# A change to a kernel

A Trainium2 kernel in raw Bass. Each change is traced through the code before it is run; then its result is given, and at the end why.

## The inputs

From the reference program:

~~~python
D_MODEL = 1024
BATCH = 1
SEQ = 1024
DEPTH = 2
CHUNK = 64
N_MEM = 256
N_HEADS = 4
HEAD_DIM = 64
BRANCH_W = N_HEADS * HEAD_DIM
N_BRANCH = 4
Q_BLOCK = 128
ROPE_BASE = 10000.0
N_EXPERTS = 16
N_GROUPS = 4
EXPERTS_PER_GROUP = N_EXPERTS // N_GROUPS
TOP_K = 2
D_EXPERT = 512
DEEPNORM_ALPHA = (2.0 * DEPTH) ** 0.25
DEEPNORM_BETA = (8.0 * DEPTH) ** -0.25
LN_EPS = 1e-5
GN_EPS = 1e-6
MASK_VALUE = -1e30
FOX_FORGET_BIAS = 2.0
COL_SIZES = (
    BRANCH_W, BRANCH_W, BRANCH_W, N_HEADS,
    BRANCH_W, BRANCH_W, BRANCH_W, BRANCH_W,
    BRANCH_W, BRANCH_W, BRANCH_W, BRANCH_W,
    BRANCH_W,
    N_BRANCH * D_MODEL,
)
SPLIT_POINTS = tuple(int(v) for v in np.cumsum(COL_SIZES)[:-1])
N_IN = int(sum(COL_SIZES))
FOX_F_COL = 3 * BRANCH_W
kernel_name = 'hybrid_fox_retnet_hgrn2_mem_moe_deepnorm'
_drawn_inputs = setup_inputs
def setup_inputs(seed: int = 0) -> dict:
    key = jax.random.key(seed)
    ks = jax.random.split(key, 16)
    nrm = jax.random.normal
    f32 = jnp.float32
    x = nrm(ks[0], (BATCH, SEQ, D_MODEL), f32)
    mem = nrm(ks[1], (BATCH, N_MEM, D_MODEL), f32)
    w_in = nrm(ks[2], (DEPTH, D_MODEL, N_IN), f32) * D_MODEL ** -0.5
    b_in = 0.02 * nrm(ks[3], (DEPTH, N_IN), f32)
    b_in = b_in.at[:, FOX_F_COL:FOX_F_COL + N_HEADS].add(FOX_FORGET_BIAS)
    w_mem_kv = nrm(ks[4], (DEPTH, D_MODEL, 2 * BRANCH_W), f32) * D_MODEL ** -0.5
    hgrn_lb = 1.0 + 0.1 * nrm(ks[5], (DEPTH, BRANCH_W), f32)
    hgrn_norm_g = 1.0 + 0.1 * nrm(ks[6], (DEPTH, HEAD_DIM), f32)
    w_branch = nrm(ks[7], (DEPTH, N_BRANCH, BRANCH_W, D_MODEL), f32) * (BRANCH_W ** -0.5) * DEEPNORM_BETA
    w_out = nrm(ks[8], (DEPTH, D_MODEL, D_MODEL), f32) * (D_MODEL ** -0.5) * DEEPNORM_BETA
    ln_g = 1.0 + 0.1 * nrm(ks[9], (DEPTH, 2, D_MODEL), f32)
    ln_b = 0.02 * nrm(ks[10], (DEPTH, 2, D_MODEL), f32)
    w_router = nrm(ks[11], (D_MODEL, N_EXPERTS), f32) * D_MODEL ** -0.5
    b_router = 0.01 * nrm(ks[12], (N_EXPERTS,), f32)
    w_e_in = nrm(ks[13], (DEPTH, N_EXPERTS, D_MODEL, 2 * D_EXPERT), f32) * D_MODEL ** -0.5
    w_e_out = nrm(ks[14], (DEPTH, N_EXPERTS, D_EXPERT, D_MODEL), f32) * (D_EXPERT ** -0.5) * DEEPNORM_BETA
    return {'x': x, 'mem': mem, 'w_in': w_in, 'b_in': b_in, 'w_mem_kv': w_mem_kv,
            'hgrn_lb': hgrn_lb, 'hgrn_norm_g': hgrn_norm_g, 'w_branch': w_branch, 'w_out': w_out,
            'ln_g': ln_g, 'ln_b': ln_b, 'w_router': w_router, 'b_router': b_router,
            'w_e_in': w_e_in, 'w_e_out': w_e_out}
def setup_inputs(seed=0):
    import zlib
    import numpy as np
    out = dict(_drawn_inputs(seed))
    spreads = {}
    factors = {'hgrn_lb': 3.127}
    for name, (base, spread) in spreads.items():
        noise = np.random.default_rng([zlib.crc32(name.encode()), seed]).standard_normal(out[name].shape)
        drawn = base * np.exp(spread * noise) if base else spread * noise
        out[name] = __import__('jax').numpy.asarray(drawn.astype(out[name].dtype))
    for name, factor in factors.items():
        out[name] = (out[name] * factor).astype(out[name].dtype)
    return out
~~~

## The kernel

This version passes the check below. Parts that the changes do not touch are left out, as marked.

~~~python
from contextlib import ExitStack
import concourse.bass as bass
from concourse import mybir
# ... lines 4 to 9 stand in the diff
P = 128
LAYERS = 2
T = 1024
D = 1024
NT = T // P
KD = D // P
H = 4
HD = 64
BW = H * HD
NBR = 4
N_MEM = 256
MT = N_MEM // P
CH = 64
E = 16
# ... lines 24 to 27 left out
HALF = 512
ALPHA = (2.0 * LAYERS) ** 0.25
LN_EPS = 1e-5
# ... lines 31 to 36 stand in the diff
C_MQ = C_HF + 4 * BW
# ... lines 38 to 41 left out
UNITS = 18
GATE_U, OUT_U = 8, 16
# ... lines 44 to 52 left out
def trunk(nc, x, mem, w_in, b_in, w_mem_kv, hgrn_lb, hgrn_norm_g, w_branch, w_out, ln_g, ln_b,
          w_router, b_router, w_e_in, w_e_out, consts, chunk_mask, out):
    with ExitStack() as ctx:
        def sb(name, shape, dt=F32):
            return ctx.enter_context(nc.sbuf_tensor(name, shape, dt))
        def pb(name):
            return ctx.enter_context(nc.psum_tensor(name, [P, 2, HALF], F32))
        per = {}
        def sem(name, per_layer=0):
# ... lines 62 to 77 stand in the diff
        CO = sb("CO", [P, N_CONST])
        hmask = sb("hmask", [P, P], I32)
        bT = sb("bT", [P, 6 + NBR * KD])
        omlb = sb("omlb", [P, BW])
        ngain = sb("ngain", [P, HD])
        wr = sb("wr", [P, KD, E])
        brt = sb("brt", [P, E])
        ON = sb("ON", [P, 2, BW])
        ZF = sb("ZF", [P, 4, NT * H])
# ... lines 87 to 91 left out
        st = sb("st", [P, 32])
# ... lines 93 to 95 left out
        tabf = sb("tabf", [P, TILES + 2])
        PA, PB, PC, PD = pb("PA"), pb("PB"), pb("PC"), pb("PD")
        def co(name):
# ... lines 99 to 112 stand in the diff
        lnp = [XT[:, 0:D], XT[:, D:2 * D], RA[:, 5 * D:6 * D], RA[:, 7 * D:8 * D]]
        zeros = RA[:, 7 * D:8 * D]
        x2 = [OT[:, (4 + i) * D:(5 + i) * D] for i in range(4)]
        xres = [XT[:, (4 + i) * D:(5 + i) * D] for i in range(2)]
# ... lines 117 to 121 left out
        def flat(psum, n=2 * HALF):
            return psum[:, :, :].rearrange("p a b -> p (a b)")[:, 0:n]
        def heads(ap, n=H):
            return ap.rearrange("p (h d) -> p h d", h=n)
        def by_bank(psum, n, c0=0):
# ... lines 127 to 135 left out
        c_ld = sem("c_ld")
        x0_ld = sem("x0_ld")
# ... lines 138 to 144 left out
        nat_ld = [sem(f"nat_ld{i}") for i in range(NT + MT)]
        bt_tr = sem("bt_tr", 1)
        nat_tr = sem("nat_tr")
        nat_a = sem("nat_a")
        nat_v = sem("nat_v")
        mt_st = sem("mt_st")
        mt_ld = sem("mt_ld", 16)
# ... lines 152 to 159 stand in the diff
        pj_v = sem("pj_v", 40)
# ... lines 161 to 205 left out
        wbr_used = sem("wbr_used", KD)
# ... lines 207 to 212 stand in the diff
        o_mm = sem("o_mm", NT)
        o_rd = sem("o_rd", NT)
        o_var = sem("o_var", NT)
# ... lines 216 to 230 left out
        wei_ld = [sem(f"wei_ld{k}") for k in range(KD)]
# ... lines 232 to 239 left out
        y_st = sem("y_st")
# ... lines 241 to 251 stand in the diff
        @block.sync
        def _(sp):
            sp.dma_start(CO[:, :], consts).then_inc(c_ld, 16)
            for t in range(NT + MT):
                if t < NT:
                    sp.dma_start(RC[:, t * D:(t + 1) * D], x[0, t * P:(t + 1) * P, :]).then_inc(nat_ld[t], 16)
# ... lines 258 to 266 stand in the diff
                    slot = u % 2
                    sp.wait_ge(w_used, at(w_used, u + 1))
                    if u == 0:
                        c0, n, src = 0, 2 * BW, w_mem_kv
                    elif u in (1, 2, 3):
                        c0, n = {1: (C_FQ, 2 * BW), 2: (C_MQ, BW), 3: (C_FV, BW + H)}[u]
                        src = w_in
                    elif u < GATE_U:
                        c0, n, src = C_RQ + (u - 4) * HALF, HALF, w_in
# ... lines 276 to 282 stand in the diff
                load_unit(1)
                for u in range(2, GATE_U):
                    load_unit(u)
                sp.wait_ge(pj_v, at(pj_v, 40))
                sp.sem_inc(passed, 1)
                with sp.Fori(0, KD // 2) as dd:
                    for b in range(2):
# ... lines 290 to 296 stand in the diff
                        sp.dma_start(WBR[b], w_branch[l, :, :, bass.ds(d * P, P)].rearrange(
                            "n (j p) c -> p (n j) c", p=P)).then_inc(wbr_ld[b], 16)
                load_unit(OUT_U)
                load_unit(OUT_U + 1)
                sp.wait_ge(g_mm, at(g_mm, 64))
                for i, src in enumerate((ln_g, ln_b)):
                    sp.dma_start(lnp[i], src[l, 0:1, :].to_broadcast([P, D])).then_inc(lnp_ld, 16)
                sp.wait_ge(x0_ld, 16)
                for i in range(4):
                    sp.wait_ge(x2_st[i], at(x2_st[i], 16))
                    sp.sem_inc(passed, 1)
# ... lines 308 to 320 left out
                with sp.Fori(0, n_tiles) as i:
                    g = g0 + i
                    e = sp.value_load(tab[0:1, bass.ds(i, 1)], min_val=0, max_val=E - 1)
                    for k in range(KD):
                        sp.wait_ge(wei_used, g * KD + (k + 1))
                        sp.dma_start(WEI[:, k, :], w_e_in[l, e, k * P:(k + 1) * P, :]).then_inc(wei_ld[k], 16)
                    sp.wait_ge(row_tr, g + l + 1)
                    sp.dma_start(ROW, rows[bass.ds(i * P + P, P), :]).then_inc(row_ld, 16)
                    for k in range(KF):
                        sp.wait_ge(weo_used, g * KF + (k + 1))
# ... lines 331 to 345 stand in the diff
            pool.dma_start(WK[0:1, 2048:2048 + 2 * BW], hgrn_lb.rearrange("l (a c) -> a (l c)", a=1)
                           ).then_inc(lb_ld, 16)
            pool.wait_ge(lb_v, 2)
# ... lines 349 to 360 stand in the diff
                for a, c0, n in ((0, C_FQ, 4), (4, C_MQ, 2), (6, C_GATE, NBR * KD)):
                    pool.dma_start(b_rows[a:a + n, :], b_in[l, c0:c0 + n * P].rearrange("(c p) -> c p", p=P)
                                   ).then_inc(par_ld, 16)
                pool.dma_start(ngain[:, :], hgrn_norm_g[bass.ds(l, 1), :].to_broadcast([P, HD])).then_inc(par_ld, 16)
                pool.dma_start(omlb[:, :], keep_rate[bass.ds(l, 1), :].to_broadcast([P, BW])).then_inc(par_ld, 16)
# ... lines 366 to 390 left out
                for t in range(NT):
# ... lines 392 to 398 left out
                    if t == 2:
                        pool.wait_ge(ln2_ld, at(ln2_ld, 32))
# ... lines 401 to 405 left out
        def _(act):
            act.preload_act_table_set("natural_log_exp_and_others")
            act.wait_ge(lb_v, 1)
# ... lines 409 to 422 stand in the diff
                        act.drain()
# ... lines 424 to 440 stand in the diff
                    t, i = units[n]
# ... lines 442 to 447 left out
                    else:
                        act.wait_ge(pt_tr, at(pt_tr, n))
                        for h in range(H):
                            q = nc.scalar.activation(s[:, h * N_MEM:(h + 1) * N_MEM],
                                                     flat(PB)[:, perm(h) * N_MEM:(perm(h) + 1) * N_MEM], ACT.Exp,
                                                     bias=nm[:, n % 2, 4 + perm(h):5 + perm(h)], scale=QK_SCALE,
                                                     accum_out=rs[:, n % 4, h:h + 1])
                        q.then_inc(p_ok, 1)
                def copy_pt(n):
# ... lines 457 to 461 left out
                    nc.scalar.copy(WK[:, (2 + n % 2) * T:(2 + n % 2) * T + w], flat(PC, w)).then_inc(pt_cp, 1)
                def copy_ot(c, branch, t):
                    act.wait_ge(ot_tr, at(ot_tr, c + 1))
# ... lines 465 to 470 stand in the diff
                        copy_pt(n - 1)
# ... lines 472 to 474 left out
                act.wait_ge(pj_v, at(pj_v, 24))
                nc.scalar.activation(RN[:, :, 3 * BW:4 * BW], RN[:, :, 3 * BW:4 * BW], ACT.Silu).then_inc(r_sil, 1)
                act.preload_act_table_set("natural_log_exp_and_others")
                for t in range(NT):
                    act.wait_ge(r_tr, at(r_tr, t + 1))
                    nc.scalar.copy(WK[:, 1792:2304], PC[:, 0, :]).then_inc(r_qk, 1)
# ... lines 481 to 494 left out
                def decays(t):
# ... lines 496 to 498 left out
                    nc.scalar.activation(hdec[:, t % 2, :, :], PB[:, 1, BW:BW + 4].rearrange("p (a b) -> p a b", a=2),
                                         ACT.Exp).then_inc(h_e, 1)
                log_forget(0)
                decays(0)
                for t in range(NT):
# ... lines 504 to 506 left out
                    nc.scalar.copy(WK[:, 2304:3072], flat(PC, 768)).then_inc(h_tc, 1)
                    if t + 1 < NT:
# ... lines 509 to 514 stand in the diff
                    nc.scalar.activation(st[:, 8:12], st[:, 4:8], ACT.Ln)
                    act.drain()
                    nc.scalar.activation(st[:, 8:12], st[:, 8:12], ACT.Exp, scale=-0.5).then_inc(h_rstd, 1)
                copy_ot(4 * NT - 1, 2, NT - 1)
# ... lines 519 to 530 stand in the diff
                        act.wait_ge(o_var, at(o_var, t + 1))
                        nc.scalar.activation(st[:, 2:3], st[:, 1:2], ACT.Ln)
                        act.drain()
                        nc.scalar.activation(st[:, 2:3], st[:, 2:3], ACT.Exp, scale=-0.5).then_inc(o_rstd, 1)
                    if t >= 1:
                        act.wait_ge(x1_tr, at(x1_tr, t))
                        nc.scalar.copy(WK[:, 2048:3072], flat(PC)).then_inc(x1_cp, 1)
                act.wait_ge(rt_v, at(rt_v, 1))
                nc.scalar.activation(WK[:, 0:NT * E], WK[:, 0:NT * E], ACT.Exp).then_inc(rt_a, 1)
# ... lines 540 to 545 left out
                with act.Fori(0, n_tiles) as i:
                    g = g0 + i
                    act.wait_ge(wei_used, g * KD + 2 * KD)
                    nc.scalar.activation(WK[:, 0:FE], PA[:, 0, :], ACT.Silu).then_inc(hid_sil, 1)
                    act.wait_ge(row_tr, g + l + 2)
                    nc.scalar.copy(ROWT, flat(PC)).then_inc(row_cp, 1)
                    act.wait_ge(y_ev, g + 2)
                    act.dma_start(rows[bass.ds(i * P, P), :], WK[:, 2048:3072]).then_inc(y_st, 16)
                    act.sem_inc(passed, 1)
                act.preload_act_table_set("natural_log_exp_and_others")
                for t in range(NT + 2):
                    if t < NT:
                        act.wait_ge(f_var, at(f_var, t + 1))
# ... lines 559 to 573 stand in the diff
            v.memset(zeros, 0.0).then_inc(zero_ok, 1)
            for s, n in ((w_used, 2), (pv_mm, 1), (pt_tr, 1), (pt_cp, 1), (o_ev, 1), (ot_cp, 1),
                         (wbr_used, 2), (g_mul, 4), (g_sig, 4), (o_rd, 2), (wei_used, KD), (weo_used, KF),
                         (y_ev, 1), (y_st, 16), (y_used, 2), (x2_st[0], 16), (x2_st[1], 16), (x2_st[2], 16), (x2_st[3], 16), (hid_ok, 1)):
                v.sem_inc(s, n)
# ... lines 579 to 585 left out
            tt(lb[:, BW:2 * BW], lb[:, BW:2 * BW], WK[0:1, 2560:2560 + BW], ALU.subtract).then_inc(lb_v, 1)
# ... lines 587 to 592 left out
            v.drain()
# ... lines 594 to 626 stand in the diff
                    v.wait_ge(cb_mm, at(cb_mm, h + 1))
                    ts(cb[:, h, :], flat(PC), -1.0 / QK_SCALE, None, ALU.mult).then_inc(cb_cp, 1)
                units = att_units()
                N = len(units)
# ... lines 631 to 647 left out
                def normalize(n):
# ... lines 649 to 655 left out
                    else:
                        nc.vector.reciprocal(rs[:, n % 4, :], rs[:, n % 4, :])
                        v.drain()
# ... lines 659 to 664 stand in the diff
                            if t == NT - 1:
                                v.wait_ge(zero_st, 16)
                            evict_proj(24 + 2 * t, RN[:, t, 0:HALF], C_RQ)
# ... lines 668 to 739 left out
                for t in range(NT):
# ... lines 741 to 751 left out
                    v.sem_inc(passed, 1)
                    nc.vector.copy_predicated(paired(AT),
                                              hmask[:, :].unsqueeze(1).unsqueeze(1).to_broadcast([P, 2, 2, P]),
# ... lines 755 to 760 stand in the diff
                    ts(st[:, 4:8], st[:, 4:8], 1.0 / HD, GN_EPS, ALU.mult, ALU.add).then_inc(h_var, 1)
                    v.wait_ge(h_rstd, at(h_rstd, t + 1))
                    tt(paired(N1), by_bank(PD, HD, 2 * P), over4(st[:, 8:12]), ALU.mult)
# ... lines 764 to 767 left out
                acc, tmp = WK[:, 2048:2560], WK[:, 2560:3072]
# ... lines 769 to 774 stand in the diff
                        tt(acc if n == 0 else tmp, sg, up, ALU.mult).then_inc(g_mul, 1)
                        v.drain()
                        if n in (1, 2):
# ... lines 778 to 803 stand in the diff
                def te(i):
                    return WK[:, i * NT * E:(i + 1) * NT * E]
# ... lines 806 to 902 left out
                with v.Fori(0, n_tiles) as i:
                    g = g0 + i
                    v.wait_ge(hid_sil, g + 1)
                    tt(WK[:, 512:1024], WK[:, 0:512], PA[:, 1, :], ALU.mult).then_inc(hid_ok, 1)
                    v.wait_ge(hid_tr, g + 1)
                    nc.vector.tensor_copy(WK[:, 1024:1536], PD[:, 0, :]).then_inc(hid_cp, 1)
                    v.wait_ge(weo_used, g * KF + 2 * KF)
# ... lines 910 to 932 stand in the diff
        @block.tensor
        def _(pe):
            mm = nc.tensor.matmul
            def transposes(dst, src, n):
# ... lines 937 to 943 stand in the diff
                    pe.wait_ge(nat_a, t - 1)
                    pe.wait_ge(nat_v, t - 1)
                src = RC[:, t * D:(t + 1) * D] if t < NT else OT[:, (t - NT) * D:(t - NT + 1) * D]
# ... lines 947 to 956 stand in the diff
                    elif j >= 18:
                        pe.wait_ge(pj_v, at(pj_v, j - 17))
# ... lines 959 to 972 stand in the diff
                nc.tensor.transpose(PD[:, 0, 0:6 + NBR * KD], b_rows, ident[0:6 + NBR * KD, 0:6 + NBR * KD]
                                    ).then_inc(bt_tr, 1)
                for u, c0, n in ((1, 0, 4), (2, 4, 2)):
                    unit_loaded(u)
# ... lines 977 to 994 stand in the diff
                for t in range(NT):
                    q = nc.tensor.transpose(flat(PC)[0:H, t * P:(t + 1) * P], ZF[:, 0, t * H:(t + 1) * H], ident)
# ... lines 997 to 1009 left out
                N = len(units)
# ... lines 1011 to 1164 left out
                pe.wait_ge(ot_cp, at(ot_cp, 4 * NT + 1))
# ... lines 1166 to 1172 stand in the diff
                            tok = slice(half * HALF, (half + 1) * HALF)
# ... lines 1174 to 1181 stand in the diff
                            z.then_inc(g_mm, 1)
                        pe.drain().then_inc(w_used, 1)
                        pe.sem_inc(wbr_used, 1)
                pe.wait_ge(mix_ok, at(mix_ok, 16))
                pe.wait_ge(g_sig, at(g_sig, 64 + 4))
# ... lines 1187 to 1189 left out
                for t in range(NT + 2):
                    if t < NT:
                        if t >= 2:
# ... lines 1193 to 1200 stand in the diff
                    if t >= 2:
                        pe.wait_ge(x1_cp, at(x1_cp, t - 1))
                        for k in range(KD):
# ... lines 1204 to 1285 left out
_INS = ['x', 'mem', 'w_in', 'b_in', 'w_mem_kv', 'hgrn_lb', 'hgrn_norm_g', 'w_branch', 'w_out', 'ln_g', 'ln_b',
        'w_router', 'b_router', 'w_e_in', 'w_e_out']
def kernel(**inputs):
    import numpy as _np
# ... lines 1290 to 1296 stand in the diff
        arrays[f"in_{name}_dram"] = a
        args.append(nc.dram_tensor(f"in_{name}_dram", a.shape, _mybir.dt.from_np(a.dtype), kind="ExternalInput").ap())
# ... lines 1299 to 1302 left out
~~~

## The check

Each version is built for the chip and then run in the instruction-level simulator with its race detector on. The run must end, and the outputs must be finite and agree with the reference within bounds. A version can fail by a data race, a semaphore race, a deadlock, NaN or inf, wrong values, a read of memory that it has not written, or a refusal by the build. The simulator fills memory that was never written with NaN and refuses most reads of bytes that still belong to an earlier tile. The race detector takes semaphore waits and drains, with what follows from them, as order. Queue order serves between TensorE's matmuls and transposes, except in the row-tile case below; on another engine it does not order a compute instruction's write after an earlier compute instruction's read, whatever the distance. It also counts as data races, when nothing orders them, two engines on one PSUM bank and 32-partition quadrant, reads included; two matmuls from different row tiles of one tiling mode into one bank and quadrant; and two Pool instructions in which different Q7 cores both read or both write the same 16 partitions, the cores being counted from each operand's start partition. A wait on an engine's compute instruction covers its earlier compute instructions. Most reads of SBUF or PSUM bytes last written under another tensor's name are refused, padding included.

## Change 1, to the kernel above

~~~diff
--- before.py
+++ after.py
@@ -4,6 +4,7 @@
 F32 = mybir.dt.float32
 I32 = mybir.dt.int32
 U32 = mybir.dt.uint32
+F16 = mybir.dt.float16
 ALU = mybir.AluOpType
 ACT = mybir.ActivationFunctionType
 AX = mybir.AxisListType
@@ -31,6 +32,10 @@
 GN_EPS = 1e-6
 QK_SCALE = HD ** -0.5
 NEG = -1e30
+SX = 2.0 ** 4
+SW = 2.0 ** 10
+UN = 1.0 / (SX * SW)
+SPARE = 2
 C_FQ, C_FK, C_FV, C_FF = 0, BW, 2 * BW, 3 * BW
 C_RQ = 3 * BW + H
 C_HF = C_RQ + 4 * BW
@@ -62,16 +67,16 @@
             s = ctx.enter_context(nc.semaphore(name))
             per[name] = per_layer
             return s
-        def dram(name, shape):
-            return nc.dram_tensor(name, shape, F32, kind="Internal").ap()
-        mem_t = dram("mem_t", [P, KD * N_MEM])
+        def dram(name, shape, dt=F32):
+            return nc.dram_tensor(name, shape, dt, kind="Internal").ap()
+        mem_t = dram("mem_t", [P, 2 * KD * N_MEM], F16)
         rows = dram("rows", [TILES * P, D])
         keep_rate = dram("keep_rate", [LAYERS, BW])
         XT = sb("XT", [P, KD * T])
         OT = sb("OT", [P, 8 * T])
         RA = sb("RA", [P, 8 * T])
         RC = sb("RC", [P, 8 * T])
-        W = [sb(f"W{i}", [P, 8, HALF]) for i in range(2)]
+        W = [sb(f"W{i}", [P, 8 + SPARE, HALF]) for i in range(2)]
         WK = sb("WK", [P, 4096])
         BR = sb("BR", [P, N_NAT])
         MKV = sb("MKV", [P, 4, BW])
@@ -99,14 +104,16 @@
             a, b = CONST[name]
             return CO[:, a:b]
         ident = co("ident")
-        XTk = XT[:, :].rearrange("p (k t) -> p k t", k=KD)
+        XS = XT[:, :].bitcast(F16).rearrange("p (s k t) -> p s k t", s=2, k=KD)
+        WS = [w[:, :, :].rearrange("p k n -> p (k n)").bitcast(F16).rearrange("p (k s n) -> p k s n", s=2, n=HALF)
+              for w in W]
         OTk = OT[:, :].rearrange("p (c t) -> p c t", c=8)
-        memT = RA[:, 0:KD * N_MEM].rearrange("p (k m) -> p k m", k=KD)
+        memS = RA[:, 0:KD * N_MEM].bitcast(F16).rearrange("p (s k m) -> p s k m", s=2, k=KD)
         qkT = RC[:, 0:6 * T].rearrange("p (c t) -> p c t", c=6)
         FV = RC[:, 6 * T:8 * T].rearrange("p (t c) -> p t c", t=NT)
         RN = RA[:, :].rearrange("p (t c) -> p t c", t=NT)
         HN = RC[:, :].rearrange("p (t c) -> p t c", t=NT)
-        MIXT = RA[:, :].rearrange("p (k t) -> p k t", k=KD)
+        MIXS = RA[:, :].bitcast(F16).rearrange("p (s k t) -> p s k t", s=2, k=KD)
         X1 = RC[:, :].rearrange("p (t c) -> p t c", t=NT)
         cb = OT[:, 2 * T:6 * T].rearrange("p (h t) -> p h t", h=H)
         WBR = [BR[:, i * T:(i + 1) * T].rearrange("p (c m) -> p c m", c=8) for i in range(2)]
@@ -152,8 +159,12 @@
         ln2_ld = sem("ln2_ld", 2 * 16)
         x1a_ok = sem("x1a_ok", 1)
         x2_tr = sem("x2_tr", NT)
+        x2_hi = sem("x2_hi", NT)
         x2_cp = sem("x2_cp", NT)
+        misc_ld = sem("misc_ld")
         w_ld = [sem(f"w_ld{i}", UNITS // 2 * 64) for i in range(2)]
+        w_hi = sem("w_hi", UNITS * 8)
+        w_lo = sem("w_lo", UNITS * 8)
         w_used = sem("w_used", UNITS)
         pj = sem("pj", 56)
         pj_a = sem("pj_a", 16)
@@ -207,6 +218,8 @@
         g_mm = sem("g_mm", 64)
         g_sig = sem("g_sig", 64)
         g_mul = sem("g_mul", 64)
+        mix_f = sem("mix_f", 16)
+        mix_hi = sem("mix_hi", 16)
         mix_ok = sem("mix_ok", 16)
         lnp_ld = sem("lnp_ld", 2 * 16)
         xr_ld = [sem(f"xr_ld{i}", 4 * 16) for i in range(2)]
@@ -241,11 +254,17 @@
         y_ld = [sem(f"y_ld{i}", 8 * 16) for i in range(2)]
         y_used = sem("y_used", NT)
         f_var = sem("f_var", NT)
-        f_rstd = sem("f_rstd", NT)
+        f_ms = sem("f_ms", NT)
         f_nrm = sem("f_nrm", NT)
         f_x2 = sem("f_x2", NT)
         x2_st = [sem(f"x2_st{i}", 2 * 16) for i in range(4)]
         passed = sem("passed")
+        def in_part(part, t):
+            if t < NT:
+                return XS[:, part, :, t * P:(t + 1) * P]
+            return memS[:, part, :, (t - NT) * P:(t - NT + 1) * P]
+        def w_width(u):
+            return {2: BW, 3: BW + H}.get(u, HALF)
         def att_units():
             return [(t, i) for t in range(NT) for i in range(ATT)]
         block = ctx.enter_context(nc.Block())
@@ -258,9 +277,9 @@
                 else:
                     sp.dma_start(OT[:, (t - NT) * D:(t - NT + 1) * D], mem[0, (t - NT) * P:(t - NT + 1) * P, :]
                                  ).then_inc(nat_ld[t], 16)
-            sp.dma_start(hmask[:, :], chunk_mask).then_inc(c_ld, 16)
-            sp.dma_start(wr[:, :, :], w_router.rearrange("(k p) e -> p k e", p=P)).then_inc(c_ld, 16)
-            sp.dma_start(brt[:, :], b_router.unsqueeze(0).to_broadcast([P, E])).then_inc(c_ld, 16)
+            sp.dma_start(hmask[:, :], chunk_mask).then_inc(misc_ld, 16)
+            sp.dma_start(wr[:, :, :], w_router.rearrange("(k p) e -> p k e", p=P)).then_inc(misc_ld, 16)
+            sp.dma_start(brt[:, :], b_router.unsqueeze(0).to_broadcast([P, E])).then_inc(misc_ld, 16)
             with sp.Fori(0, LAYERS) as l:
                 at = lambda s, n: l * per[s.name] + n
                 def load_unit(u):
@@ -276,7 +295,7 @@
                     else:
                         c0, n, src = (u - OUT_U) * HALF, HALF, w_out
                     for q in range(4):
-                        sp.dma_start(W[slot][:, 2 * q:2 * q + 2, 0:n],
+                        sp.dma_start(W[slot][:, SPARE + 2 * q:SPARE + 2 * q + 2, 0:n],
                                      src[l, 256 * q:256 * q + 256, c0:c0 + n].rearrange("(k p) n -> p k n", p=P)
                                      ).then_inc(w_ld[slot], 16)
                 load_unit(0)
@@ -290,7 +309,7 @@
                         d = dd * 2 + b
                         sp.wait_ge(w_used, at(w_used, GATE_U + 1) + d)
                         for n in range(NBR):
-                            sp.dma_start(W[b][:, :, n * P:(n + 1) * P],
+                            sp.dma_start(W[b][:, SPARE:8 + SPARE, n * P:(n + 1) * P],
                                          w_in[l, :, bass.ds(C_GATE + n * D + d * P, P)].rearrange(
                                              "(k p) c -> p k c", p=P)).then_inc(w_ld[b], 16)
                         sp.wait_ge(wbr_used, at(wbr_used, 1) + d)
@@ -331,15 +350,13 @@
                         sp.dma_start(WEO[:, k, :], w_e_out[l, e, k * P:(k + 1) * P, :]).then_inc(weo_ld[k], 16)
                 sp.wait_ge(mt_st, 16)
                 sp.wait_ge(weo_used, (g0 + n_tiles) * KF + KF)
-                sp.dma_start(RA[:, 0:KD * N_MEM], mem_t).then_inc(mt_ld, 16)
+                sp.dma_start(RA[:, 0:KD * N_MEM].bitcast(F16), mem_t).then_inc(mt_ld, 16)
                 sp.sem_inc(passed, 1)
             for i in range(4):
                 sp.wait_ge(x2_st[i], LAYERS * per[x2_st[i].name] + 16)
         def gain(pool, l, t):
             pool.wait_ge(f_nrm, l * NT + t + 1)
             r = x2[t % 4]
-            nc.gpsimd.tensor_tensor(r, r, lnp[2], ALU.mult)
-            pool.drain()
             nc.gpsimd.tensor_tensor(r, r, lnp[3], ALU.add).then_inc(f_x2, 1)
         @block.gpsimd
         def _(pool):
@@ -349,12 +366,6 @@
             pool.dma_start(keep_rate.rearrange("l (a c) -> a (l c)", a=1), WK[0:1, 3072:3072 + 2 * BW]
                            ).then_inc(lb_st, 16)
             pool.wait_ge(lb_st, 16)
-            for t in (NT, NT + 1):
-                pool.wait_ge(nat_ld[t], 16)
-            pool.dma_start(out[0], x[0]).then_inc(x0_ld, 16)
-            pool.wait_ge(nat_a, NT + MT)
-            pool.wait_ge(nat_v, NT + MT)
-            pool.dma_start(mem_t, RA[:, 0:KD * N_MEM]).then_inc(mt_st, 16)
             with pool.Fori(0, LAYERS) as l:
                 at = lambda s, n: l * per[s.name] + n
                 pool.dma_start(BR[:, :], b_in[bass.ds(l, 1), C_FV:C_MQ].to_broadcast([P, N_NAT])).then_inc(par_ld, 16)
@@ -409,14 +420,34 @@
             nc.scalar.activation(WK[0:1, 3072:3072 + 2 * BW], WK[0:1, 2048:2048 + 2 * BW], ACT.Exp).then_inc(lb_a, 1)
             for t in range(NT + MT):
                 act.wait_ge(nat_tr, t + 1)
-                dst = XTk[:, 0:4, t * P:(t + 1) * P] if t < NT else memT[:, 0:4, (t - NT) * P:(t - NT + 1) * P]
-                nc.scalar.copy(dst, [PA, PB][t % 2][:, 0, :].rearrange("p (k q) -> p k q", k=4)).then_inc(nat_a, 1)
+                nc.scalar.activation(in_part(0, t), flat([PA, PB][t % 2]).rearrange("p (k q) -> p k q", k=8),
+                                     ACT.Copy, scale=SX).then_inc(nat_a, 1)
+            act.wait_ge(nat_v, NT + MT)
+            act.dma_start(mem_t, RA[:, 0:KD * N_MEM].bitcast(F16)).then_inc(mt_st, 16)
+            act.dma_start(out[0], x[0]).then_inc(x0_ld, 16)
             act.wait_ge(zero_ok, 1)
             act.dma_start(rows.rearrange("(n p) d -> p n d", p=P),
                           zeros.unsqueeze(1).to_broadcast([P, TILES, D])).then_inc(zero_st, 16)
             with act.Fori(0, LAYERS) as l:
                 at = lambda s, n: l * per[s.name] + n
+                def high_parts(u, chunks=range(8), d=None, b=None):
+                    slot = u % 2 if b is None else b
+                    c0, w0 = (8 * u, 64 * (u // 2 + 1)) if d is None else (8 * u + d * 8, 64 * (u // 2 + 1) + d * 32)
+                    n = w_width(u)
+                    for k in chunks:
+                        if k == 0:
+                            act.wait_ge(w_ld[slot], at(w_ld[slot], w0))
+                        if k >= SPARE:
+                            act.wait_ge(w_lo, at(w_lo, c0 + k - SPARE + 1))
+                        nc.scalar.activation(WS[slot][:, k, 0, 0:n], W[slot][:, k + SPARE, 0:n], ACT.Copy, scale=SW
+                                             ).then_inc(w_hi, 1)
+                high_parts(0)
+                high_parts(1)
                 for j in range(16):
+                    if j == 8:
+                        high_parts(2)
+                    if j == 14:
+                        high_parts(3)
                     if j == 4:
                         act.wait_ge(bt_tr, at(bt_tr, 1))
                         nc.scalar.copy(bT[:, :], PD[:, 0, 0:6 + NBR * KD])
@@ -424,17 +455,19 @@
                     act.wait_ge(pj, at(pj, j + 1))
                     src = PA[:, j % 2, :]
                     if j < 4:
-                        nc.scalar.copy(MKV[:, j, :], src[:, 0:BW]).then_inc(pj_a, 1)
+                        nc.scalar.activation(MKV[:, j, :], src[:, 0:BW], ACT.Copy, scale=UN).then_inc(pj_a, 1)
                     else:
                         c, half = (j - 4) // 2, j % 2
                         nc.scalar.activation(qkT[:, c, half * HALF:(half + 1) * HALF], src, ACT.Identity,
-                                             bias=bT[:, c:c + 1]).then_inc(pj_a, 1)
+                                             bias=bT[:, c:c + 1], scale=UN).then_inc(pj_a, 1)
+                high_parts(4)
                 act.wait_ge(pj_v, at(pj_v, NT))
                 nc.scalar.activation(ZF[:, 1, :], ZF[:, 0, :], ACT.Abs)
                 act.drain()
                 nc.scalar.activation(ZF[:, 2, :], ZF[:, 1, :], ACT.Exp, scale=-1.0)
                 act.drain()
                 nc.scalar.activation(ZF[:, 3, :], ZF[:, 2, :], ACT.Ln, bias=1.0).then_inc(z_a, 1)
+                high_parts(5)
                 units = att_units()
                 N = len(units)
                 def softmax_exp(n):
@@ -465,6 +498,9 @@
                     nc.scalar.copy(OTk[:, 2 * branch:2 * branch + 2, t * P:(t + 1) * P],
                                    PD[:, 1, 0:BW].rearrange("p (j q) -> p j q", j=2)).then_inc(ot_cp, 1)
                 for n in range(N + 3):
+                    if N - 4 <= n < N:
+                        i = n - (N - 4)
+                        high_parts(6 + i // 2, range(4 * (i % 2), 4 * (i % 2) + 4))
                     if n < N:
                         softmax_exp(n)
                     if 1 <= n <= N:
@@ -509,6 +545,8 @@
                         decays(t + 1)
                     if t >= 1:
                         copy_ot(3 * NT + t - 1, 2, t - 1)
+                    if t >= 4:
+                        high_parts(GATE_U, range(2 * (t - 4), 2 * (t - 4) + 2))
                     act.wait_ge(h_o, at(h_o, t + 1))
                     nc.scalar.activation(paired(WK[:, 3840:4096]), by_bank(PD, HD, 2 * P), ACT.Square).then_inc(h_sq, 1)
                     act.wait_ge(h_var, at(h_var, t + 1))
@@ -519,12 +557,21 @@
                 with act.Fori(0, KD // 2) as dd:
                     for q in range(16):
                         b, n = q // 8, q % 4
+                        if q % 8 == 2:
+                            high_parts(GATE_U + 1 + b, d=2 * dd, b=1 - b)
                         act.wait_ge(g_mm, at(g_mm, q + 1) + dd * 16)
                         act.wait_ge(g_mul, at(g_mul, q + 1) + dd * 16)
                         act.sem_inc(passed, 1)
                         bank = [PA, PB][(q % 4) // 2][:, q % 2, :]
                         nc.scalar.activation(WK[:, (q % 4) * HALF:(q % 4 + 1) * HALF], bank, ACT.Sigmoid,
-                                             bias=bT[:, bass.ds(dd * 2 + (6 + n * KD + b), 1)]).then_inc(g_sig, 1)
+                                             bias=bT[:, bass.ds(dd * 2 + (6 + n * KD + b), 1)], scale=UN
+                                             ).then_inc(g_sig, 1)
+                        if n == 3:
+                            act.wait_ge(mix_f, at(mix_f, q // 4 + 1) + dd * 4)
+                            act.sem_inc(passed, 1)
+                            nc.scalar.activation(MIXS[:, 0, bass.ds(dd * 2 + b, 1), q // 4 % 2 * HALF:(q // 4 % 2 + 1) * HALF],
+                                                 WK[:, 3072:3584].unsqueeze(1), ACT.Copy, scale=SX).then_inc(mix_hi, 1)
+                high_parts(OUT_U + 1)
                 act.preload_act_table_set("natural_log_exp_and_others")
                 for t in range(NT + 1):
                     if t < NT:
@@ -559,15 +606,17 @@
                         b = 4 * (t % 2)
                         nc.scalar.activation(st[:, b + 2:b + 3], st[:, b + 1:b + 2], ACT.Ln)
                         act.drain()
-                        nc.scalar.activation(st[:, b + 2:b + 3], st[:, b + 2:b + 3], ACT.Exp, scale=-0.5
-                                             ).then_inc(f_rstd, 1)
+                        nc.scalar.activation(st[:, b + 2:b + 3], st[:, b + 2:b + 3], ACT.Exp, scale=-0.5)
+                        act.drain()
+                        nc.scalar.activation(x2[t % 4], x2[t % 4], ACT.Copy, scale=st[:, b + 2:b + 3]
+                                             ).then_inc(f_nrm, 1)
                     if t >= 2:
                         act.wait_ge(f_x2, at(f_x2, t - 1))
                         act.dma_start(out[0, (t - 2) * P:(t - 1) * P, :], x2[(t - 2) % 4]
                                       ).then_inc(x2_st[(t - 2) % 4], 16)
                         act.wait_ge(x2_tr, at(x2_tr, t - 1))
-                        nc.scalar.copy(XTk[:, :, (t - 2) * P:(t - 1) * P],
-                                       flat([PA, PB][t % 2]).rearrange("p (k q) -> p k q", k=8)).then_inc(x2_cp, 1)
+                        nc.scalar.activation(in_part(0, t - 2), flat([PA, PB][t % 2]).rearrange("p (k q) -> p k q", k=8),
+                                             ACT.Copy, scale=SX).then_inc(x2_hi, 1)
         @block.vector
         def _(v):
             tt, ts, stt = nc.vector.tensor_tensor, nc.vector.tensor_scalar, nc.vector.scalar_tensor_tensor
@@ -594,33 +643,50 @@
             ts(ex[:, BW:2 * BW], ex[:, BW:2 * BW], -1.0, 1.0, ALU.mult, ALU.add)
             v.memset(ex[:, 0:BW], 1.0)
             v.drain().then_inc(lb_v, 1)
-            v.wait_ge(c_ld, 64)
+            v.wait_ge(c_ld, 16)
+            def low_part(dst, src, scale, high):
+                return stt(dst, src, scale, high, ALU.mult, ALU.subtract)
             for t in range(NT + MT):
-                v.wait_ge(nat_tr, t + 1)
-                dst = XTk[:, 4:8, t * P:(t + 1) * P] if t < NT else memT[:, 4:8, (t - NT) * P:(t - NT + 1) * P]
-                nc.vector.tensor_copy(dst, [PA, PB][t % 2][:, 1, :].rearrange("p (k q) -> p k q", k=4)
-                                      ).then_inc(nat_v, 1)
+                v.wait_ge(nat_a, t + 1)
+                low_part(in_part(1, t), flat([PA, PB][t % 2]).rearrange("p (k q) -> p k q", k=8), SX, in_part(0, t)
+                         ).then_inc(nat_v, 1)
+            v.wait_ge(misc_ld, 48)
             with v.Fori(0, LAYERS) as l:
                 at = lambda s, n: l * per[s.name] + n
+                def low_parts(u, chunks=range(8), d=None, b=None):
+                    slot = u % 2 if b is None else b
+                    c0 = 8 * u if d is None else 8 * u + d * 8
+                    n = w_width(u)
+                    for k in chunks:
+                        v.wait_ge(w_hi, at(w_hi, c0 + k + 1))
+                        low_part(WS[slot][:, k, 1, 0:n], W[slot][:, k + SPARE, 0:n], SW, WS[slot][:, k, 0, 0:n]
+                                 ).then_inc(w_lo, 1)
                 v.memset(rstate[:, :, :], 0.0)
                 v.memset(hstate[:, 0, 0, :, :], 0.0)
                 v.wait_ge(par_ld, at(par_ld, 96))
+                for u in range(4):
+                    low_parts(u)
                 for t in range(NT):
                     v.wait_ge(pj, at(pj, 17 + t))
                     src = PA[:, t % 2, :]
-                    tt(FV[:, t, :], src[:, 0:BW], BR[:, 0:BW], ALU.add)
-                    tt(ZF[:, 0, t * H:(t + 1) * H], src[:, BW:BW + H], BR[:, BW:BW + H], ALU.add).then_inc(pj_v, 1)
+                    stt(FV[:, t, :], src[:, 0:BW], UN, BR[:, 0:BW], ALU.mult, ALU.add)
+                    stt(ZF[:, 0, t * H:(t + 1) * H], src[:, BW:BW + H], UN, BR[:, BW:BW + H], ALU.mult, ALU.add
+                        ).then_inc(pj_v, 1)
+                    if t % 2 == 1:
+                        low_parts(4, range(t - 1, t + 1))
                 v.wait_ge(z_a, at(z_a, 1))
                 stt(ZF[:, 0, :], ZF[:, 0, :], 0.0, ZF[:, 3, :], ALU.min, ALU.subtract).then_inc(z_v, 1)
                 def evict_proj(j, dst, c0):
                     v.wait_ge(pj, at(pj, j + 1))
-                    tt(dst, PA[:, j % 2, :], BR[:, c0 - C_FV:c0 - C_FV + HALF], ALU.add).then_inc(pj_v, 1)
+                    stt(dst, PA[:, j % 2, :], UN, BR[:, c0 - C_FV:c0 - C_FV + HALF], ALU.mult, ALU.add
+                        ).then_inc(pj_v, 1)
                 lf_row, c_sum = WK[0:H, 2 * T:3 * T], WK[0:H, 3 * T:4 * T]
                 v.wait_ge(lf_tr, at(lf_tr, 1))
                 nc.vector.tensor_copy(lf_row, flat(PC)[0:H, :])
                 v.drain()
                 nc.vector.tensor_tensor_scan(c_sum, co("ones")[0:H, 0:1].to_broadcast([H, T]), lf_row, 0.0,
                                              ALU.mult, ALU.add).then_inc(c_row, 1)
+                low_parts(5)
                 evict_proj(24, RN[:, 0, 0:HALF], C_RQ)
                 evict_proj(25, RN[:, 0, HALF:2 * HALF], C_RQ + HALF)
                 for h in range(H):
@@ -659,6 +725,9 @@
                         tt(heads(ON[:, 1, :]), heads(PD[:, 0, 0:BW]), over(rs[:, n % 4, :], HD), ALU.mult
                            ).then_inc(o_ev, 1)
                 for n in range(N + 2):
+                    if N - 4 <= n < N:
+                        i = n - (N - 4)
+                        low_parts(6 + i // 2, range(4 * (i % 2), 4 * (i % 2) + 4))
                     if n < N:
                         if units[n][1] == 0 and units[n][0] > 0:
                             t = units[n][0]
@@ -755,6 +824,8 @@
                                               by_bank(PA, P, P)).then_inc(h_am, 1)
                     if t + 1 < NT:
                         decayed(t + 1)
+                    if t >= 4:
+                        low_parts(GATE_U, range(2 * (t - 4), 2 * (t - 4) + 2))
                     v.wait_ge(h_sq, at(h_sq, t + 1))
                     nc.vector.tensor_reduce(st[:, 4:8], heads(WK[:, 3840:4096]), AX.X, ALU.add)
                     v.drain()
@@ -769,6 +840,8 @@
                 with v.Fori(0, KD // 2) as dd:
                     for q in range(16):
                         b, half, n = q // 8, q // 4 % 2, q % 4
+                        if q % 8 == 2:
+                            low_parts(GATE_U + 1 + b, d=2 * dd, b=1 - b)
                         v.wait_ge(g_sig, at(g_sig, q + 5) + dd * 16)
                         sg = WK[:, (q % 4) * HALF:(q % 4 + 1) * HALF]
                         up = [PC, PD][(q % 4) // 2][:, q % 2, :]
@@ -778,26 +851,33 @@
                             tt(acc, acc, tmp, ALU.add)
                             v.drain()
                         if n == 3:
-                            tt(MIXT[:, bass.ds(dd * 2 + b, 1), half * HALF:(half + 1) * HALF],
-                               acc.unsqueeze(1), tmp.unsqueeze(1), ALU.add).then_inc(mix_ok, 1)
+                            mix = WK[:, 3072:3584]
+                            tt(mix, acc, tmp, ALU.add).then_inc(mix_f, 1)
+                            v.wait_ge(mix_hi, at(mix_hi, q // 4 + 1) + dd * 4)
+                            v.sem_inc(passed, 1)
+                            hi, lo = (MIXS[:, i, bass.ds(dd * 2 + b, 1), half * HALF:(half + 1) * HALF] for i in range(2))
+                            low_part(lo, mix.unsqueeze(1), SX, hi).then_inc(mix_ok, 1)
                             v.drain()
-                def norm_stats(r, done, b=0):
+                low_parts(OUT_U + 1)
+                def norm_stats(r, done, b=0, scale=1.0):
                     for i in range(2):
                         nc.vector.bn_stats(st[:, 8 + 6 * i:14 + 6 * i], r[:, i * HALF:(i + 1) * HALF])
                     v.drain()
                     nc.vector.bn_aggr(st[:, b:b + 2], st[:, 8:20])
                     v.drain()
-                    ts(st[:, b + 1:b + 2], st[:, b + 1:b + 2], LN_EPS, None, ALU.add).then_inc(done, 1)
+                    ts(st[:, b + 1:b + 2], st[:, b + 1:b + 2], scale * scale, LN_EPS, ALU.mult, ALU.add).then_inc(done, 1)
                 for t in range(NT):
                     v.wait_ge(o_mm, at(o_mm, t + 1))
                     v.wait_ge(xr_ld[t % 2], at(xr_ld[t % 2], 16 * (t // 2 + 1)))
                     if t >= 2:
                         v.wait_ge(o_x1, at(o_x1, t - 1))
                     r = WK[:, (t % 2) * D:(t % 2 + 1) * D]
-                    stt(r, xres[t % 2], ALPHA, flat([PA, PB][t % 2]), ALU.mult, ALU.add).then_inc(o_rd, 1)
-                    v.drain()
-                    norm_stats(r, o_var)
+                    stt(r, xres[t % 2], ALPHA / UN, flat([PA, PB][t % 2]), ALU.mult, ALU.add).then_inc(o_rd, 1)
+                    v.drain()
+                    norm_stats(r, o_var, 0, UN)
                     v.wait_ge(o_rstd, at(o_rstd, t + 1))
+                    ts(st[:, 2:3], st[:, 2:3], UN, None, ALU.mult)
+                    v.drain()
                     ts(r, r, st[:, 0:1], st[:, 2:3], ALU.subtract, ALU.mult).then_inc(o_nrm, 1)
                 v.wait_ge(lg_mm, at(lg_mm, NT))
                 v.wait_ge(o_x1, at(o_x1, NT))
@@ -910,23 +990,28 @@
                     v.wait_ge(y_st, (g + 1) * 16)
                     nc.vector.tensor_copy(WK[:, 2048:3072], flat(PB)).then_inc(y_ev, 1)
                 v.wait_ge(x1a_ok, at(x1a_ok, 1))
-                for t in range(NT + 1):
+                for t in range(NT + 3):
                     if t < NT:
                         v.wait_ge(y_ld[t % 2], at(y_ld[t % 2], 32 * (t // 2 + 1)))
                         if t >= 4:
                             v.wait_ge(x2_st[t % 4], at(x2_st[t % 4], 32))
                             v.wait_ge(x2_tr, at(x2_tr, t - 3))
                         y1, y2 = (OT[:, (2 * (t % 2) + j) * D:(2 * (t % 2) + j + 1) * D] for j in range(2))
-                        r = x2[t % 4]
+                        r, b = x2[t % 4], 4 * (t % 2)
                         stt(r, y1, m12[:, 2, t:t + 1], X1[:, t, :], ALU.mult, ALU.add)
                         v.drain()
                         stt(r, y2, m12[:, 3, t:t + 1], r, ALU.mult, ALU.add).then_inc(y_used, 1)
                         v.drain()
-                        norm_stats(r, f_var, 4 * (t % 2))
-                    if t >= 1:
-                        v.wait_ge(f_rstd, at(f_rstd, t))
-                        r, b = x2[(t - 1) % 4], 4 * ((t - 1) % 2)
-                        ts(r, r, st[:, b:b + 1], st[:, b + 2:b + 3], ALU.subtract, ALU.mult).then_inc(f_nrm, 1)
+                        if t >= 2:
+                            v.wait_ge(f_nrm, at(f_nrm, t - 1))
+                        if t == 0:
+                            v.wait_ge(ln2_ld, at(ln2_ld, 32))
+                        norm_stats(r, f_ms, b)
+                        stt(r, r, st[:, b:b + 1], lnp[2], ALU.subtract, ALU.mult).then_inc(f_var, 1)
+                    if t >= 3:
+                        v.wait_ge(x2_hi, at(x2_hi, t - 2))
+                        low_part(in_part(1, t - 3), flat([PA, PB][(t - 3) % 2]).rearrange("p (k q) -> p k q", k=8), SX,
+                                 in_part(0, t - 3)).then_inc(x2_cp, 1)
                 for i in range(4):
                     v.wait_ge(x2_st[i], at(x2_st[i], 48))
                     v.sem_inc(passed, 1)
@@ -937,7 +1022,7 @@
                 for k in range(n):
                     q = nc.tensor.transpose(flat(dst)[:, k * P:(k + 1) * P], src[:, k * P:(k + 1) * P], ident)
                 return q
-            pe.wait_ge(c_ld, 64)
+            pe.wait_ge(c_ld, 16)
             for t in range(NT + MT):
                 pe.wait_ge(nat_ld[t], 16)
                 if t >= 2:
@@ -947,10 +1032,15 @@
                 transposes([PA, PB][t % 2], src, 8).then_inc(nat_tr, 1)
             pe.wait_ge(nat_a, NT + MT)
             pe.wait_ge(nat_v, NT + MT)
+            pe.wait_ge(misc_ld, 48)
             with pe.Fori(0, LAYERS) as l:
                 at = lambda s, n: l * per[s.name] + n
+                def product(dst, lhs, rhs, first, last):
+                    mm(dst, lhs(0), rhs(0), start=first, stop=False)
+                    mm(dst, lhs(0), rhs(1), start=False, stop=False)
+                    return mm(dst, lhs(1), rhs(0), start=False, stop=last)
                 def unit_loaded(u):
-                    pe.wait_ge(w_ld[u % 2], at(w_ld[u % 2], 64 * (u // 2 + 1)))
+                    pe.wait_ge(w_lo, at(w_lo, 8 * (u + 1)))
                 def bank_free(j):
                     if 2 <= j < 18:
                         pe.wait_ge(pj_a, at(pj_a, j - 1))
@@ -959,14 +1049,15 @@
                 def project(j, n, lhs, rhs):
                     bank_free(j)
                     for k in range(KD):
-                        q = mm(PA[:, j % 2, 0:n], lhs(k), rhs(k), start=k == 0, stop=k == KD - 1)
+                        q = product(PA[:, j % 2, 0:n], lambda i: lhs(k, i), lambda i: rhs(k, i), k == 0, k == KD - 1)
                     q.then_inc(pj, 1)
                     return q
                 unit_loaded(0)
                 for j in range(2):
-                    project(j, BW, lambda k: W[0][:, k, j * P:(j + 1) * P], lambda k: memT[:, k, :])
+                    project(j, BW, lambda k, i: WS[0][:, k, i, j * P:(j + 1) * P], lambda k, i: memS[:, i, k, :])
                 for j in range(2):
-                    project(2 + j, BW, lambda k: memT[:, k, j * P:(j + 1) * P], lambda k: W[0][:, k, BW:2 * BW])
+                    project(2 + j, BW, lambda k, i: memS[:, i, k, j * P:(j + 1) * P],
+                            lambda k, i: WS[0][:, k, i, BW:2 * BW])
                 pe.drain().then_inc(w_used, 1)
                 pe.wait_ge(par_ld, at(par_ld, 96))
                 pe.sem_inc(passed, 1)
@@ -977,18 +1068,19 @@
                     for c in range(n):
                         for half in range(2):
                             project(4 + (c0 + c) * 2 + half, HALF,
-                                    lambda k: W[u % 2][:, k, c * P:(c + 1) * P],
-                                    lambda k: XTk[:, k, half * HALF:(half + 1) * HALF])
+                                    lambda k, i: WS[u % 2][:, k, i, c * P:(c + 1) * P],
+                                    lambda k, i: XS[:, i, k, half * HALF:(half + 1) * HALF])
                     pe.drain().then_inc(w_used, 1)
                 unit_loaded(3)
                 for t in range(NT):
-                    project(16 + t, BW + H, lambda k: XTk[:, k, t * P:(t + 1) * P], lambda k: W[1][:, k, 0:BW + H])
+                    project(16 + t, BW + H, lambda k, i: XS[:, i, k, t * P:(t + 1) * P],
+                            lambda k, i: WS[1][:, k, i, 0:BW + H])
                 pe.drain().then_inc(w_used, 1)
                 def project_pair(first, t, which, j):
                     u = first + which
                     if t == 0:
                         unit_loaded(u)
-                    project(j, HALF, lambda k: XTk[:, k, t * P:(t + 1) * P], lambda k: W[u % 2][:, k, :])
+                    project(j, HALF, lambda k, i: XS[:, i, k, t * P:(t + 1) * P], lambda k, i: WS[u % 2][:, k, i, :])
                     if t == NT - 1:
                         pe.drain().then_inc(w_used, 1)
                 pe.wait_ge(z_v, at(z_v, 1))
@@ -1166,7 +1258,7 @@
                 pe.sem_inc(passed, 1)
                 with pe.Fori(0, KD // 2) as dd:
                     for b in range(2):
-                        pe.wait_ge(w_ld[b], at(w_ld[b], 64 * (GATE_U // 2 + 1)) + dd * 64)
+                        pe.wait_ge(w_lo, at(w_lo, 8 * (GATE_U + 1 + b)) + dd * 16)
                         pe.wait_ge(wbr_ld[b], at(wbr_ld[b], 16) + dd * 16)
                         for q in range(8 * b, 8 * b + 8):
                             half, n = q // 4 % 2, q % 4
@@ -1174,8 +1266,9 @@
                             pe.wait_ge(g_sig, at(g_sig, q + 1) + dd * 16)
                             pe.wait_ge(g_mul, at(g_mul, q + 1) + dd * 16)
                             for k in range(KD):
-                                z = mm([PA, PB][(q % 4) // 2][:, q % 2, :], W[b][:, k, n * P:(n + 1) * P],
-                                       XTk[:, k, tok], start=k == 0, stop=k == KD - 1)
+                                z = product([PA, PB][(q % 4) // 2][:, q % 2, :],
+                                            lambda i: WS[b][:, k, i, n * P:(n + 1) * P],
+                                            lambda i: XS[:, i, k, tok], k == 0, k == KD - 1)
                             for j in range(2):
                                 z = mm([PC, PD][(q % 4) // 2][:, q % 2, :], WBR[b][:, 2 * n + j, :],
                                        OTk[:, 2 * n + j, tok], start=j == 0, stop=j == 1)
@@ -1193,8 +1286,8 @@
                             pe.wait_ge(o_rd, at(o_rd, t + 1))
                         for half in range(2):
                             for k in range(KD):
-                                q = mm([PA, PB][t % 2][:, half, :], MIXT[:, k, t * P:(t + 1) * P], W[half][:, k, :],
-                                       start=k == 0, stop=k == KD - 1)
+                                q = product([PA, PB][t % 2][:, half, :], lambda i: MIXS[:, i, k, t * P:(t + 1) * P],
+                                            lambda i: WS[half][:, k, i, :], k == 0, k == KD - 1)
                         q.then_inc(o_mm, 1)
                         if t == NT - 1:
                             pe.drain().then_inc(w_used, 2)
@@ -1290,7 +1383,7 @@
     import concourse.bacc as _bacc
     from concourse import mybir as _mybir
     from concourse.bass_utils import run_bass_kernel_spmd as _run
-    nc = _bacc.Bacc("TRN2", target_bir_lowering=False, num_devices=1)
+    nc = _bacc.Bacc("TRN2", target_bir_lowering=False, num_devices=1, dynamic_dma_scratch_size=8192)
     arrays, args = {}, []
     tables, mask = constants()
     for name, a in [(n, _np.ascontiguousarray(inputs[n])) for n in _INS] + [("tables", tables), ("chunk_mask", mask)]:
~~~

### Trace

1. The hunks in order.
 - F16, SX=16, SW=1024, UN=1/16384 and SPARE=2 are added.
 - `mem_t` becomes fp16 [P,4096]. Each `W` becomes [P,10,512]. XS, WS, memS and MIXS are fp16 hi/lo views.
 - New semaphores are `x2_hi`, `misc_ld`, `w_hi`/`w_lo` (144 per layer), `mix_f`, `mix_hi` and `f_ms`.
 - Sync: raw weights land in rows 2..9, and `misc_ld` covers three loads.
 - Pool: the gain multiply, the `mem_t` and `out` DMAs and their waits go.
 - Scalar: high parts, UN scales, the mix high part, the x2 rstd scale and the x2 high part.
 - Vector: low parts, UN scales, a reordered tail with two extra trips.
 - TensorE: three fp16 matmuls per product, waits on `w_lo`.
 - Build: DMA scratch 8192.

2. View sizes. XT holds 8192 fp32, or 16384 fp16, which is 2·8·1024. memS takes RA[0:2048], or 4096 fp16, which is 2·8·256 and equals `mem_t`. A WS row is 2·512 fp16, or 2048 bytes, exactly one W row. All are views of the same tensors, so no name changes hands.

3. Space. W grows by 2·2·512·4 = 8192 bytes per partition. The Trainium skill's SBUF page puts the descriptor scratch at 16 KiB per partition; 8192 gives back 8192 bytes. Growth and relief cancel against a version that fitted. The smaller ring loses two large Pool copies; the remaining printed Pool loads have long contiguous runs.

4. Does the in-place split overwrite raw data? Raw chunk k sits in row k+2, and its parts go to row k. For k=0 and 1, rows 0 and 1 hold only the slot's previous unit, and `w_ld` follows `w_used`. For k=2, row 2 holds raw chunk 0: `act.wait_ge(w_lo, at(w_lo, c0 + k - SPARE + 1))` asks c0+1, so low part 0 has read it. Scalar's own earlier read is covered too, because that low part waited on `w_hi`. Vector's low part 2 writes half of row 2 after `w_hi` c0+3, which Scalar signalled after `w_lo` c0+1. At k=7 the wait is c0+6, chunk 5 in row 7. Order holds throughout.

5. Unit counts. Slot 0 takes units 0,2,…,16 and slot 1 takes 1,3,…,17, each nine loads, 576 = `UNITS // 2 * 64`. Unit 9 waits 64·5=320 on slot 1, its fifth load. Unit 10 waits 64·6=384 on slot 0, its sixth. With dd=3, q=10 the unit is 16, waiting 384+192=576, the ninth load of slot 0, which is `load_unit(OUT_U)`. `high_parts(OUT_U + 1)` waits 576 on slot 1. TensorE waits 72 then 80, plus 16·dd, for gate units 8 and 9 onward.

6. Deadlock in the first projections? Scalar at j=8 asks for unit 2, whose load needs `w_used` 3, hence unit 0 done at j=3. At j=14 it asks for unit 3, needing unit 1, whose last j=11 needs `pj_a` 10. Vector does units 0..3 with no other wait. Unit 4: Scalar chunk 2 needs low part 0, done by Vector at t=1 after `pj` 18; projection 17 needs only `pj_a` 16. Chunk 7 needs low part 5, done at t=5. Scalar then waits `pj_v` 8, raised at t=7 before low parts 6 and 7. Unit 5 follows `z_a` on Scalar and `c_row` on Vector, needing only its load and one another.

7. Units 6 and 7 at N-4 ≤ n < N. Unit 6's load needs unit 4 finished, that is projection 38, whose bank needs `pj_v` 21, the t=6 eviction. ATT is not printed. The printed all-heads memory branch suggests five units per tile, so N=40 and n=36 follows the t=7 evictions at n=35. A value of 2 would make n=12 precede the t=6 eviction and lock. The layout favours five; the line is left out.

8. The gate's unit 8 in the HGRN loop at t ≥ 4 needs unit 6 done and `pj_v` 40. Projections use PA, and `by_bank(PA, P, P)` shows HGRN scores in PA, so projections should precede that loop; the issuing lines are left out. Scalar's high part comes after `decays(t + 1)`, Vector's low part after `decayed(t + 1)`; neither waits on the other backwards.

9. Gate loop. At q=2 both engines convert unit 9 after q=1. At q=10, unit 10 needs TensorE done with unit 8 at q=7, which needs `g_sig` and `g_mul` 8, preset 4, so only q ≤ 3 processed. The mix: Vector writes WK[3072:3584] after a drain, raises `mix_f`; Scalar waits q//4+1+4·dd; Vector waits the same on `mix_hi`, subtracts, drains. The next mix write at q+4 follows both reads. The skipped-over WK region has no printed later writer in this loop.

10. Values. Projections come out scaled by 2^14; MKV, qkT, FV, ZF, the natural rows and the sigmoid all take UN. The branch products stay fp32 and unscaled. The output norm uses ALPHA/UN, variance times UN² plus eps, and rstd times UN, so it is exact up to rounding. Weights scaled reach a few hundred and inputs some tens, far below fp16 overflow. Dropping lo·lo costs about 2^-22.

11. Matmul flags: `start=first` only on the first of three in a chain. On the TensorE page of the Trainium skill such a flag clears the bank's written bits once; later ones accumulate. Each project runs its group from start to stop in one bank of `PA` before the next begins, so no group is cut.

12. Prologue. Scalar's `mem_t` DMA waits `nat_v` 10, and Vector waited `nat_a` 10, so both halves have landed. Transpose t+2 waits on both readers; Vector reads the bank only after `nat_a`, so there is no bank clash. `c_ld` now gets 16 alone and both printed waiters ask 16; `misc_ld` 48 precedes the layer loop on Vector and TensorE. What Pool's removed waits ordered for `b_rows` depends on its unprinted place.

13. Tail. Vector drains after `bn_aggr`, then raises `f_var` on the centred-gain product. Scalar's wait on it also covers the variance write. Scalar computes rstd, drains, scales x2, raises `f_nrm`; Pool then only adds. St columns repeat every two tiles, held by `f_nrm` t-1. At t=7 that asks 6 tiles, through tile 5. lnp[2] is guarded by `ln2_ld` at t=0.

14. Tail deadlock? Scalar at t waits transposes of tile t-2, needing `x2_cp` of tile t-4, which Vector gives at t-1 after `x2_hi` from Scalar's trip t-2. Trips end at t=9 on Scalar and t=10 on Vector, both for tile 7. No cycle appears.

15. Operands. fp16 outputs go to SBUF only; Vector takes one PSUM input at most; Scalar's per-partition scale is a [P,1] operand, which ACTIVATE admits.

16. Weighing. No certain fault was met. The riskiest access is the in-place high part over raw rows, closed by the `w_lo` wait; the residual risk lies in the unprinted ATT and `b_rows` lines. The forecast is a pass.

Verdict before the run: it passes the check (chance of passing: 77 in 100).

### Result

The version failed with a data race.

~~~text
RaceCondition: Single-core race (core 0)
WRITE(RA) without proper synchronization with prior op READ(RA) that updates mt_st to 16, but this WRITE only waited on mt_st >= 0. The prior op is SDMA packets on HWDGE queue of Activation (qActDynamicHW) engines 0,1,2,3,4,5,6,7,8,9,10,11,12,13,14,15 (#0 on engine 0).
Prior Instruction I-961 : ACT DMACopy wait:S[nat_v]>=10 out=[dt.float16@mem_t_set:[[4096, 128], [1, 4096]]] in=[dt.float16@RA_set:[[16384, 128], [1, 4096]]] queue=qActDynamicHW mode=Copy oob_is_err=True cce_op=AluOpType.bypass single_packet=False ant_dge_precooked=True  update:S[mt_st]+=16
Current Instruction I-2804 : DVE TensorScalarPtr wait:S[pj]>=R[DVE_tmp_2801] out=[dt.float32@RA_set:[[8192, 128], [1, 512]]] in=[dt.float32@PA_set:[[1024, 128], [1, 512]], 0.00006103515625, dt.float32@BR_set+260:[[2308, 128], [1, 512]]] op0=AluOpType.mult reverse0=False op1=AluOpType.add reverse1=False apply_transpose=False is_tensor_scalar_addr=False is_scalar_tensor_tensor=True is_tensor_tensor_scan=False negate_second_output=False  update:S[pj_v]++1
~~~

## Trying a fix

The prior op is Scalar's `act.dma_start(mem_t, RA[:, 0:KD * N_MEM].bitcast(F16))`, which reads 4096 fp16, or fp32 columns 0 to 2047 of RA, and adds 16 to `mt_st`. The current one is Vector's `evict_proj(24, RN[:, 0, 0:HALF], C_RQ)`, which writes RA columns 0 to 511. Its `pj` wait orders the matmuls but not this DMA. Before the change Pool issued the copy ahead of its `par_ld` loads on its own queue, where later writes follow earlier reads within a ring, and Vector waited `par_ld` 96. Moving the copy to Scalar's queue removed that cover; the `zero_st` wait comes only at t = 7. Vector must wait `mt_st` 16 before RN's first write. That also covers projection 25 and tile 1. The moved `out` copy keeps Sync's `x0_ld` wait.

~~~diff
--- before.py
+++ after.py
@@ -688,4 +688,5 @@
                                              ALU.mult, ALU.add).then_inc(c_row, 1)
                 low_parts(5)
+                v.wait_ge(mt_st, 16)
                 evict_proj(24, RN[:, 0, 0:HALF], C_RQ)
                 evict_proj(25, RN[:, 0, HALF:2 * HALF], C_RQ + HALF)
~~~

The wait counts the copy's full 16, so all its reads of RA precede every RN write. The copy depends only on the prologue's `nat_v` 10, so no cycle arises, and `mt_st` rises once, so the same bound holds in both layers. No count or space changes. The remaining risk is a second fault hidden behind this early stop: the later weight splits, the gate loop or the reordered tail, whose traced waits appear to hold. Chance of passing: 77 in 100.

The patched version passed the check.

The run confirms that the `mt_st` wait closes the reported race and that no second fault stops the check; the patched version was not run on a chip. The patch cures the fault and keeps the whole change, the copy on Scalar's queue included. It gives up only the overlap of that copy with projection 24's eviction and what Vector does after it. No other printed place needs mending.

## Why change 1 failed

The deciding rule is on the DMA page of the Trainium skill: a DMA's completion semaphore is the order to rely on. Scalar's later compute increments show only that the copy was issued.

Before the change, the ring order protected these lines. Within one queue of one SDMA engine, a later descriptor's completion guarantees that earlier ones finished reading, and Vector waited `at(par_ld, 96)`, all six loads queued behind the copy. That this satisfied the checker is likely.

Chip harm is unsettled: later `w_ld` increments are strongly ordered across an SDMA engine's queues, but each engine takes packets from its queues in turn, so the printed text does not fix whether the copy's descriptors count as earlier.

The trace in hindsight. Step 12 went wrong. It checked "Scalar's `mem_t` DMA waits `nat_v` 10", and so only that the data had landed before the read. No step asked when the read ends or who next writes `RA`. Step 1 noted that Pool's "`mem_t` and `out` DMAs and their waits go", but the implied order that left with them was never listed.

The printed code showed it. Searching `mt_st` finds only one wait, `sp.wait_ge(mt_st, 16)` at the layer's end, while `RN` and `memS` are both views that begin at the first column of `RA`. The neighbouring DMA gave the pattern: `zeros` in `RA` is guarded by `v.wait_ge(zero_st, 16)`, at the last tile.

Step 12 ended on `b_rows`, and step 16 named the in-place split as the riskiest access; that split was traced correctly, and the patched version passed with it unchanged. The recounted semaphore values in steps 5, 6, 13 and 14 hold.

To carry over. When a DMA moves to another engine's queue, list the later loads on the old queue whose semaphore vouched for the end of its reads. Then find the writers of its source bytes and require that each be ordered after the end of the DMA's reads. A wait on the DMA's own semaphore, at the writer or earlier in a chain that reaches it, gives this order. So does a wait for a later DMA that follows it in the ring of every engine that it uses.
